# A change to a kernel

A Trainium2 kernel in Tile. Each change is traced through the code before it is run; then its result is given, and at the end why.

## The inputs

From the reference program:

~~~python
D_MODEL = 1024
BATCH = 1
SEQ = 512
DEPTH = 1
D_MIX = D_MODEL
SSM_WIDTH = D_MIX // 4
POOL_WIDTH = D_MIX // 4
ATT_WIDTH = D_MIX // 2
N_PROJ = SSM_WIDTH + POOL_WIDTH + 3 * ATT_WIDTH
SSM_GROUP = 16
SSM_GROUPS = SSM_WIDTH // SSM_GROUP
SSM_STATE = 64
SSM_DT_MIN = 1e-3
SSM_DT_MAX = 1e-1
POOL_WINDOWS = (2, 4, 8, 16)
POOL_GROUP = POOL_WIDTH // len(POOL_WINDOWS)
ATT_HEAD_DIM = 64
ATT_HEADS = ATT_WIDTH // ATT_HEAD_DIM
MOBA_BLOCK = 256
MOBA_TOPK = 3
MOBA_Q_CHUNK = 32
REL_BUCKETS = 32
REL_MAX_DIST = 128
MOE_GROUPS = 4
MOE_EXPERTS_PER_GROUP = 4
MOE_EXPERTS = MOE_GROUPS * MOE_EXPERTS_PER_GROUP
MOE_TOPK = 2
D_EXPERT = D_MODEL // 4
RMS_EPS = 1e-6
NEG_INF = -1e30
kernel_name = 'hybrid_s5_pool_moba_hmoe'
~~~

The reference program's inputs, by name, type and shape:

~~~text
x: float32 [1, 512, 1024]
rel_bias: float32 [32, 8]
norm1_g: float32 [1, 1024]
w_in: float32 [1, 1024, 2048]
ssm_a_re: float32 [1, 16, 64]
ssm_a_im: float32 [1, 16, 64]
ssm_log_dt: float32 [1, 16]
ssm_b_re: float32 [1, 16, 64, 16]
ssm_b_im: float32 [1, 16, 64, 16]
ssm_c_re: float32 [1, 16, 16, 64]
ssm_c_im: float32 [1, 16, 16, 64]
ssm_d: float32 [1, 256]
ssm_glu_w: float32 [1, 256, 256]
ssm_glu_b: float32 [1, 256]
pool_w: float32 [1, 4, 64, 64]
pool_b: float32 [1, 256]
pool_scale: float32 [1, 256]
w_out: float32 [1, 1024, 1024]
norm2_g: float32 [1, 1024]
moe_group_w: float32 [1, 1024, 4]
moe_group_b: float32 [1, 4]
moe_router_w: float32 [1, 4, 1024, 4]
moe_router_b: float32 [1, 4, 4]
moe_w_gate: float32 [1, 16, 1024, 256]
moe_w_up: float32 [1, 16, 1024, 256]
moe_w_down: float32 [1, 16, 256, 1024]
final_norm_g: float32 [1024]
~~~

## The kernel

This version passes the check below. Parts that the changes do not touch are left out, as marked.

~~~python
import math
from contextlib import ExitStack
import numpy as np
import concourse.bass as bass
import concourse.tile as tile
from concourse import bass_utils, mybir
F16 = mybir.dt.float16
F32 = mybir.dt.float32
I32 = mybir.dt.int32
U32 = mybir.dt.uint32
AF = mybir.ActivationFunctionType
ALU = mybir.AluOpType
AX = mybir.AxisListType
PSUM = bass.MemoryType.PSUM
DRAM = bass.MemoryType.DRAM
P = 128
D = 1024
S = 512
KD = D // P
NT = S // P
NPROJ = 2048
G = 16
GH = 8
NS = 64
H = 16
T = 8
NCH = S // T
HD = 64
NPAIR = 4
NB = 32
TW = 576
VW = TW + HD - 1
NE = 16
FE = 256
NEG = -1e30
EPS = 1e-6
SA = 16.0
SW = 256.0
ISC = 1.0 / (SA * SW)
PI = math.pi
CAPACITY = 96
STG = 5
LOW = -3.0e38
SP_COLS = 3 * GH + 4 * GH * H
C_ID = 0
C_TRI = P
C_IOTA = 2 * P
C_EBASE = C_IOTA + 4
C_EYE = C_EBASE + NE
C_W16 = C_EYE + H
C_WIN = C_W16 + NE
C_RC = C_WIN + 2
C_SPARE = C_RC + 32
C_TOK = C_SPARE + 2 * NT
C_ELIM = C_TOK + NT
C_COL = C_ELIM + NE
C_W = C_COL + P
LOG = None
OPT = dict(xg1=0, wr=6, dpc=0, fly=3, back=1, mtp=1, gu6=("xT",1), nxt=3, p15=("scatd",3), inflight=9, dpta=0.4, dpy=0, rawx=4, hold=(9,0,0), holdx=2, ux=0, load="b", rs=False, v0rank=2, v0pool=None, mr=0)
def _free(ap):
    n = 1
    for s in ap.shape[1:]:
        n *= s
    return n
def _bytes(ap):
    n = mybir.dt.size(ap.dtype)
    for s in ap.shape:
        n *= s
    return n
class _Engine:
    def __init__(self, flow, name, real, cost):
        self._flow, self._name, self._real, self._cost = flow, name, real, cost
    def __getattr__(self, op):
        f = getattr(self._real, op)
        def issue(*args, **kw):
            r = f(*args, **kw)
            out = kw["out"] if "out" in kw else args[0]
            self._flow.charge(self._name, op, *self._cost(op, out, args, kw))
            if LOG is not None:
                LOG.append((r.ins.name, self._name, op, self._flow.t))
            return r
        return issue
class Flow:
    GAP = 0.1
# ... lines 85 to 89 left out
        self.live = []
# ... lines 91 to 100 left out
        self.sp = _Engine(self, "sp", nc.sync, self._sp)
    @staticmethod
    def _pe(op, out, args, kw):
        n = _free(out)
        wide = mybir.dt.size(args[1].dtype) == 4
        if op == "transpose":
            t = n * (2 if wide else 1) / 2400
        else:
            t = max(n * 4, 480) / 2400 if wide else max(n, 60) / 2400
            if out.shape[0] <= 64:
                t *= 0.55
        return t + 0.003, None
    @staticmethod
    def _dve(op, out, args, kw):
        src = [x for x in list(args[1:]) + list(kw.values()) if hasattr(x, "shape")]
        n = max([_free(out)] + [_free(x) for x in src])
        ps = any(x.space == PSUM for x in [out] + src)
        fast = op in ("tensor_copy", "tensor_scalar") and not ps
        if op == "memset":
            return n / 1900 + 0.01, None
        if op == "reciprocal":
            n *= 6.1
        return (n * (0.5 if fast else 1.0) + (120 if ps else 65)) / 960, None
    def _act(self, op, out, args, kw):
        if op == "dma_start":
            return 0.06, _bytes(out) / 360e3
        t = (_free(args[1]) + 112) / 1200 + (0.09 if "bias" in kw or "accum_out" in kw else 0)
        f = args[2] if len(args) > 2 else None
        if f not in (None, AF.Copy, AF.Square) and f != self.table:
            self.table = f
            t += 1.28
        return t, None
    @staticmethod
    def _pool(op, out, args, kw):
        n = _free(out)
        if op == "indirect_dma_start":
            return 1.05, _bytes(kw["in_"]) / 360e3
        if op == "dma_start":
            return 1.0, _bytes(out) / 360e3
        if op == "tensor_tensor":
            return 0.1 + n * 0.0024, None
        if op == "memset":
            return 0.05 + n / 950, None
        return 0.1 + n * 0.0036, None
    @staticmethod
    def _sp(op, out, args, kw):
        return 0.06, _bytes(out) / 360e3
    def charge(self, eng, op, busy, dma):
        if eng != self.cur:
            self.t += self.GAP if self.cur == "pe" else 0.0
            self.cur = eng
        s = max(self.t, self.free.get(eng, 0.0))
        self.free[eng] = s + busy
        self.t = s + busy + (0.0 if eng == "pe" else self.GAP)
        if dma is not None:
            q = max(self.t + 1.2, self.free.get("dma", 0.0))
            self.free["dma"] = q + dma
            self.done = max(self.done, q + dma + 1.0)
    def sig(self, *names):
        self.sigs += [(n, False) for n in names]
    def sig_dma(self, *names):
        self.sigs += [(n, True) for n in names]
    def give(self, *toks):
        self.gives += [(k, False) for k in toks]
    def give_dma(self, *toks):
        self.gives += [(k, True) for k in toks]
    def tokens(self, name, n):
        self.tok.setdefault(name, []).extend([self.t] * n)
    def spawn(self, rank, gen):
        self.live.append([rank, gen, self.t, None])
    def _head(self, s):
        try:
            h = next(s[1])
        except StopIteration:
            return False
        s[3] = h if isinstance(h, tuple) else (h,)
        return True
# ... lines 178 to 234 left out
def hybrid_trunk_kernel(tc, a, out, cap=CAPACITY, dbg=None):
    nc = tc.nc
    ES = ExitStack
    CAP = cap
    NSLOT = NE * CAP
    NXT = OPT["nxt"]
    fl = Flow(nc)
    v, act, pe, pool, sp = fl.v, fl.act, fl.pe, fl.pool, fl.sp
    M = {}
    def dump(name, ap):
        if dbg is not None and name in dbg:
            nc.gpsimd.dma_start(dbg[name], ap)
# ... lines 247 to 249 left out
    dram = top.enter_context(tc.tile_pool(name="dram", bufs=1, space=DRAM))
    def pool_of(es, name, bufs=1, side="left"):
        return es.enter_context(tc.tile_pool(name=name, bufs=bufs, side=side, reuse_waits="tile"))
    x_scr = dram.tile([NSLOT + 2 * S, 2 * D], F16, name="x_scr")
    m_scr = dram.tile([NSLOT + 2 * S, 2], F32, name="m_scr")
    acc_scr = dram.tile([S + P, D], F32, name="acc_scr")
    kp_scr = dram.tile([H, G, 15 * H], F32, name="kp_scr")
    cov_scr = dram.tile([P, NE, NT], F32, name="cov_scr")
    t_scr = dram.tile([8, HD * (VW + 1)], F32, name="t_scr")
    phE, phP, phR, phQ, phA, phX = (ES() for _ in range(6))
    cst = pool_of(top, "cst")
    stage = pool_of(top, "stage", STG)
    bk = pool_of(phX, "bk")
    prep = pool_of(phP, "prep")
    GU = (("s0a", "s0b"), ("p4", "p5"), ("p0", "p1"), ("p8", "p9"), ("p10", "p11"), ("p2", "p7"), ("g6a", "g6b"))
    DN = ("s0d", "p6", "p12", "p13", "p3", "p14", "p15")
    def page(tag, shape, dt, name):
        src = M["s0"] if tag[0] == "s" else M["late"] if tag[0] == "g" else bk
        return src.tile(shape, dt, tag=tag, name=name)
    cpk = cst.tile([P, C_W], F32, name="cpk")
    ident = cpk[:, C_ID:C_ID + P]
    nhalf = cst.tile([P, 1], F32, name="nhalf")
    v.memset(nhalf, -0.5)
    hpi = cst.tile([P, 1], F32, name="hpi")
    v.memset(hpi, PI / 2)
    small = cst.tile([P, 6], F32, name="small")
    slot_i = cst.tile([P, NT, 2], I32, name="slot_i")
    cov = cst.tile([P, NE, NT], F32, name="cov")
    ss2 = cst.tile([P, NT, 2], F32, name="ss2")
    hot = cst.tile([P, NT, 2, NE], F16, name="hot")
    base16 = cst.tile([1, NE], F16, name="base16")
    tri16 = cst.tile([P, P], F16, name="tri16")
    one16 = cst.tile([P, P], F16, name="one16")
    zero = cst.tile([P, 512], F16, name="zero")
    cnt = cst.tile([P, 1], F32, name="cnt")
    flag = cst.tile([1, 1], I32, name="flag")
    psA = phA.enter_context(tc.tile_pool(name="psA", bufs=1, space=PSUM))
    BANKS = {"mm": 3, "at": 2, "tr": 2, "po": 1}
    for k_, n_ in BANKS.items():
        fl.tokens(k_, n_)
    def bank(tag, name):
        return psA.tile([P, 512], F32, tag=tag, name=name, bufs=BANKS[tag])
    gp_ = pool_of(phQ, "gp_", 1, "right")
    rw = gp_.tile([P, KD, 20], F32, name="rw")
    rbias = gp_.tile([P, 20], F32, name="rbias")
    pw_sb = gp_.tile([P, 2, P], F32, name="pw_sb")
    ap_ = pool_of(phE, "ap_", 1, "right")
    tb = ap_.tile([P, NPAIR, TW], F32, name="tb")
# ... lines 298 to 307 left out
    xs4 = cst.tile([P, 512], F32, name="xs4")
    xts = cst.tile([P, NXT, 2 * KD, CAP], F16, name="xts")
    PASSES = ((0, 0), (1, 0), (0, 1))
    def split(hi, lo, src, scale):
        act.activation(hi, src, AF.Copy, scale=scale)
        v.scalar_tensor_tensor(lo, src, scale, hi, ALU.mult, ALU.subtract)
    def split_steps(hi, lo, src, scale, on_pool, end):
        if on_pool:
            act.activation(src, src, AF.Copy, scale=scale)
            act.activation(hi, src, AF.Copy)
            yield "pool"
            pool.tensor_tensor(lo, src, hi, ALU.subtract)
        else:
            act.activation(hi, src, AF.Copy, scale=scale)
            yield "dve"
            v.scalar_tensor_tensor(lo, src, scale, hi, ALU.mult, ALU.subtract)
        end()
    def less_busy(margin):
        return fl.free.get("dve", 0.0) > max(fl.t, fl.free.get("pool", 0.0)) + margin
    g1 = gp_.tile([P, D], F32, tag="g", name="g1")
    spar = prep.tile([P, SP_COLS], F32, name="spar")
    sd = prep.tile([32, GH], F32, name="sd")
# ... lines 330 to 360 left out
    def stage_load(key, srcs, shape):
        st = stage.tile([P, 1024], F32, tag="stg", name="st_" + "_".join(str(k) for k in key))
        stv = st.rearrange("p (a b) -> p a b", a=shape[0])
        if len(srcs) == 1:
            sp.dma_start(stv, srcs[0])
        else:
            for i, p_ in enumerate(srcs):
                sp.dma_start(stv[:, i, :], p_)
        staged[key] = stv
        fl.sig_dma(key)
    UNITS = ("v0", "u", "q0", "k0", "p", "q1", "k1", "v1")
    COL0 = {"u": 0, "p": 256, "q0": 512, "q1": 768, "k0": 1024, "k1": 1280, "v0": 1536, "v1": 1792}
    def s_unit_loads():
        for i, u in enumerate(UNITS):
            src = a["w_in"][:, COL0[u]:COL0[u] + 256].rearrange("(k p) n -> p k n", p=P)
            for j in range(2):
                yield "sp", ((("xl", 1) if OPT["load"] in ("base", "c") else ("wl",0) if OPT["load"]=="a" and j and 0 else "wgo"),) if i == 0 else (("start", UNITS[i - 2]),) if i > 1 else (("xl", OPT["ux"]),), ("stg",)
                stage_load(("ld", u, j), [src[:, 4 * j:4 * j + 4, :]], [4, 256])
                if i == 0:
                    fl.sig(("wl", j))
    def staged_split(rank, key, hi, lo, on_pool, left, *sigs):
        def end():
            fl.give("stg")
            left[0] -= 1
            if not left[0]:
                fl.sig(*sigs)
        fl.spawn(rank, split_steps(hi, lo, staged.pop(key), SW, on_pool, end))
    def s_unit_splits():
        for i, u in enumerate(UNITS):
            left = [2]
            for j in range(2):
                yield "act", (("ld", u, j),) + (("rs",) if OPT["rs"] or i else ()), ("win",) if j == 0 else ()
                if j == 0:
                    wt[u] = page(f"p{12 + i % 2}", [P, 2, KD, 256], F16, "w_" + u)
                w = wt[u][:, :, 4 * j:4 * j + 4, :]
                staged_split(OPT["v0rank"] if i == 0 else 2, ("ld", u, j), w[:, 0], w[:, 1], less_busy(1.0) if i or OPT["v0pool"] is None else OPT["v0pool"], left, ("w", u))
    def s_norm1(t):
        yield "act", (("x", t), "g1") + (("cpk",) if OPT["load"] == "base" else ())
        junk = xs4.bitcast(F16)
        ss, ms, rs = (prep.tile([P, 1], F32, name=f"{n}{t}") for n in ("ss", "ms", "rs"))
# ... lines 401 to 416 left out
    def s_norm1_out(t, q, pt):
        yield "act"
        pv = pt.rearrange("p (i n) -> p i n", i=4)
        split(hT[0][:, q * 4:q * 4 + 4, t * P:(t + 1) * P],
              hT[1][:, q * 4:q * 4 + 4, t * P:(t + 1) * P], pv, SA)
        fl.give("tr")
        fl.sig(("hT", t, q))
    HT = tuple(("hT", t, q) for t in range(NT) for q in range(2))
    are, aim, ldt = (spar[:, i * GH:(i + 1) * GH] for i in range(3))
# ... lines 426 to 429 left out
    def sm():
        n_small[0] += 1
        return prep.tile([P, GH], F32, tag=f"sm{n_small[0]}", name=f"sm{n_small[0]}")
    def shaped(t, shape):
        n = 1
        for s_ in shape:
            n *= s_
        t = t[:, :n]
        if len(shape) == 2:
            t = t.rearrange("p (a b) -> p a b", a=shape[0])
        if len(shape) == 3:
            t = t.rearrange("p (a b c) -> p a b c", a=shape[0], b=shape[1])
        return t
    def cmul(rr, ii, ar, ai, br, bi, shape, neg=False):
        t_ = shaped(tmp_d, shape)
        v.tensor_tensor(t_, ai, bi, ALU.mult)
        v.tensor_tensor(rr, ar, br, ALU.mult)
        v.tensor_tensor(rr, rr, t_, ALU.subtract)
        v.tensor_tensor(t_, ai, br, ALU.mult)
        v.tensor_tensor(ii, ar, bi, ALU.mult)
        v.tensor_tensor(ii, ii, t_, ALU.add)
    def cmul_p(rr, ii, ar, ai, br, bi, shape, nai=None, nbi=None):
        t_ = shaped(tmp_p, shape)
        tt = pool.tensor_tensor
        tt(t_, ai, bi, ALU.mult)
        tt(rr, ar, br, ALU.mult)
        tt(rr, rr, t_, ALU.subtract)
        tt(t_, ai if nai is None else nai, br, ALU.mult)
        tt(ii, ar, bi if nbi is None else nbi, ALU.mult)
        tt(ii, ii, t_, ALU.add)
    def bc3(x2, n):
        return x2.unsqueeze(2).to_broadcast([P, GH, n])
    pw = prep.tile([P, 2, 9, GH], F32, name="pw")
    bb = prep.tile([P, 2, GH, H], F32, name="bb")
    eph = (s1a[:, 0:512].rearrange("p (g c) -> p g c", g=GH), s1b[:, 1152:1664].rearrange("p (g c) -> p g c", g=GH))
    epn = prep.tile([P, 2, GH, NCH], F32, name="epn")
    nrm2 = prep.tile([P, GH, NCH], F32, name="nrm2")
    r8t = prep.tile([P, GH, NCH], F32, name="r8t")
# ... lines 468 to 470 left out
    bbd = prep.tile([P, 2, GH, 2, H], F32, name="bbd")
    dk = prep.tile([32, GH, H], F32, name="dk")
# ... lines 473 to 528 left out
    def s_prep_b():
        def bj(x):
            return x.unsqueeze(2).to_broadcast([P, GH, T, H])
        def pj(r):
            return pw[:, r, 0:T, :].rearrange("p j g -> p g j").unsqueeze(3).to_broadcast([P, GH, T, H])
        t_ = shaped(tmp_d, [GH, T, H])
        for (r, x, y, op) in ((0, 0, 1, ALU.subtract), (1, 1, 0, ALU.add)):
# ... lines 536 to 538 left out
            bl = prep.tile([P, GH, T, H], F32, tag="bl", name=f"bl{r}")
# ... lines 540 to 559 left out
        for _ in range(3):
# ... lines 561 to 591 left out
    def s_prep_c():
# ... lines 593 to 596 left out
        ncim = prep.tile([P, GH, H], F32, name="ncim")
        npw = prep.tile([P, T + 1, GH], F32, name="npw")
        act.activation(ncim, cim, AF.Copy, scale=-1.0)
        act.activation(npw, pw[:, 1], AF.Copy, scale=-1.0)
        def gj(x, j0, j1):
            return x[:, j0:j1, :].rearrange("p j g -> p g j").unsqueeze(3).to_broadcast([P, GH, j1 - j0, H])
        def gh_(x, n):
            return x.unsqueeze(2).to_broadcast([P, GH, n, H])
# ... lines 605 to 620 left out
        kt = prep.tile([32, GH, T, H], F32, tag="bl", name="kt")
# ... lines 622 to 682 left out
    def s_clear():
        for r in range(0, NSLOT + 2 * S, P):
            yield "sp", ("zero", ("start", "k0"))
            sp.dma_start(x_scr[r:r + P, :].rearrange("p (j c) -> p j c", c=512),
                         zero.unsqueeze(1).to_broadcast([P, 4, 512]))
        yield "sp"
        sp.dma_start(acc_scr[S:S + P, :].rearrange("r (j c) -> r j c", c=256),
                     zero.bitcast(F32).unsqueeze(1).to_broadcast([P, 4, 256]))
        sp.dma_start(m_scr[0:NSLOT, :], a["meta0"])
# ... lines 692 to 705 left out
    def mm_chunks(lst, n=8):
        for i in range(0, len(lst), n):
            yield "pe"
            for f in lst[i:i + n]:
                f()
# ... lines 711 to 728 left out
    def u_out(q, pu):
        yield "act"
        act.activation(u_sb["t"][:, :, q * 2:q * 2 + 2, :].rearrange("p g j h -> p j g h"),
                       pu.rearrange("p (j g h) -> p j g h", j=2, g=G), AF.Copy, scale=ISC)
        fl.give("mm")
        fl.sig(("u", q))
    def unit_cm(w, u):
        for m in range(2):
            yield "pe", (), ("mm",)
            ps = bank("mm", f"ps_{u}{m}")
            lst = []
            for ip, (sh, sw_) in enumerate(PASSES):
                for k in range(KD):
                    lst.append(lambda sh=sh, sw_=sw_, k=k, ip=ip: pe.matmul(
                        ps, w[:, sw_, k, m * P:(m + 1) * P], hT[sh][:, k, :],
                        start=(ip == 0 and k == 0), stop=(ip == 2 and k == KD - 1)))
            yield from mm_chunks(lst, 6)
            fl.spawn(1, cm_out(ps, u, m))
    def cm_out(ps, u, m):
        yield "act", (), ("plp",) if u == "p" else ()
        if u[0] in "qk":
            b = int(u[1])
            i, sc = (0, ISC * HD ** -0.5) if u[0] == "q" else (1, ISC)
            act.activation(qk[b][:, i, m, :], ps, AF.Copy, scale=sc)
            fl.give("mm")
            fl.sig((u[0], 2 * b + m))
        else:
            yield from pool_out(ps, m)
    def unit_v(w, b):
        for t in range(NT):
            yield "pe", (("hT", t, 0), ("hT", t, 1)), ("mm",)
            ps = bank("mm", f"ps_v{b}{t}")
            lst = []
            for ip, (sh, sw_) in enumerate(PASSES):
                for k in range(KD):
                    lst.append(lambda sh=sh, sw_=sw_, k=k, ip=ip: pe.matmul(
                        ps[:, 0:256], hT[sh][:, k, t * P:(t + 1) * P], w[:, sw_, k, :],
                        start=(ip == 0 and k == 0), stop=(ip == 2 and k == KD - 1)))
            yield from mm_chunks(lst, 12)
            fl.spawn(1, v_out(ps, b, t))
    def v_out(ps, b, t):
        yield "act"
        act.activation(v_sb[:, t, b * 256:(b + 1) * 256], ps[:, 0:256], AF.Copy, scale=ISC)
        fl.give("mm")
        fl.sig(("v", b, t))
    def s_ssm():
        XT = {"wa": xs_[0], "wb": xs_[1], "zt": xs_[2], "U": xs_[3], "glw": xs4}
        def sw(shape, tag):
            n = "abcd"[:len(shape) - 1]
            return XT[tag].rearrange(f"p ({' '.join(n)}) -> p {' '.join(n)}",
                                     **{c: k for c, k in zip(n, shape[1:])})
        yield "pe", HT
        U = sw([P, G, NCH], "U")
# ... lines 782 to 819 left out
        L = NCH - 1
        sv = sw([P, 2, GH, NCH], "wb")
        def unwind(r, x, y, op):
            eng = v if r else pool
            yield "dve" if r else "pool"
            eng.memset(sv[:, r, :, 0:1], 0.0)
            t_ = zt[:, r]
            eng.tensor_tensor(sv[:, r, :, 1:], s_[:, 0, :, :L], epn[:, x, :, :L], ALU.mult)
            eng.tensor_tensor(t_[:, :, :L], s_[:, 1, :, :L], epn[:, y, :, :L], ALU.mult)
            eng.tensor_tensor(sv[:, r, :, 1:], sv[:, r, :, 1:], t_[:, :, :L], op)
            fl.sig(("sprev", r))
# ... lines 831 to 857 left out
        for q, py in enumerate(pys):
# ... lines 859 to 872 left out
        sig = sw([P, 2, S], "wb")
# ... lines 874 to 893 left out
    PAD = 16
    def pool_out(ps, m):
        pp = scr_a[:, 0:528]
        sa = scr_a[:, 528:1056]
# ... lines 898 to 901 left out
        def add(o, x, y):
            pool.tensor_tensor(o, x, y, ALU.add)
# ... lines 904 to 942 left out
    def s_attend(tiles):
        while tiles:
            m, hp = tiles.pop(0)
            W = P * (m + 1)
            for b in range(2):
                qt = 2 * m + b
                yield "pe", (("q", hp), ("k", hp), "tb"), ("at",) if b else ("at", "pts")
                if b == 0:
                    pts = ap_.tile([P, NT, 2, P], F32, tag="pts", name=f"pts{m}_{hp}", bufs=2)
# ... lines 952 to 958 left out
                one = lambda n: ap_.tile([P, 1], F32, tag=n, name=f"{n}{m}_{hp}_{b}", bufs=4)
                yield "dve", (), ("pr",)
                pr = ap_.tile([P, S], F32, tag="pr", name=f"pr{m}_{hp}_{b}", bufs=3)
# ... lines 962 to 992 left out
    ATT = tuple(("att", m, hp) for m in range(NT) for hp in range(NPAIR))
    wo_t, x2_t, R_ = {}, {}, {}
    def s_wo_loads():
        for nh in range(2):
            cols = slice(nh * 512, (nh + 1) * 512)
            for kk in range(4):
                need = ((("att", NT - 1, 1),) if kk < 2 else (("lde", 3, 0, 1),)) if nh else (("start", "q1"),)
                yield "sp", need, ("stg",)
                rows = a["w_out"][kk * 256:(kk + 1) * 256, cols]
                if kk == 0:
                    src = rows.rearrange("(g q h) n -> q g h n", q=2, h=H)
                    stage_load(("ldo", nh, kk), [src[0], src[1]], [2, 512])
                else:
                    stage_load(("ldo", nh, kk), [rows.rearrange("(k p) n -> p k n", p=P)], [2, 512])
    def s_wo_splits():
        half = tuple(("att", m, hp) for m in range(NT) for hp in range(2))
        free = {(0, 0): ("cl", ("pool", 0), ("pool", 1), "bv"), (0, 1): (), (1, 0): half, (1, 1): ("wo_a",)}
        tags = {(0, 0): "p2", (0, 1): "p3", (1, 0): "p7", (1, 1): "p2"}
        for nh in range(2):
            for kk in range(4):
                kh = kk // 2
                yield "act", (("ldo", nh, kk),) + free[nh, kh]
                if kk % 2 == 0:
                    wo_t[nh, kh] = page(tags[nh, kh], [P, 2, 4, 512], F16, f"wo{nh}_{kh}")
                w = wo_t[nh, kh][:, :, 2 * (kk % 2):2 * (kk % 2) + 2, :]
                staged_split(2, ("ldo", nh, kk), w[:, 0], w[:, 1], less_busy(1.0), [1], ("wo", nh, kk))
    g2_t = {}
    def s_wo_rest():
        yield "sp", ("ssm",)
        for t in range(NT):
# ... lines 1023 to 1025 left out
            if t == 0:
                g2_t["g"] = gp_.tile([P, D], F32, tag="g", name="g2")
# ... lines 1028 to 1062 left out
    def x2_out(m, nh, px):
        yield "dve", (("xr", m), "rest")
        xs = x2_t[m][:, nh * 512:(nh + 1) * 512]
        v.scalar_tensor_tensor(xs, px, ISC, xs, ALU.mult, ALU.add)
        fl.give("mm")
        fl.sig(("x2", m, nh))
        yield "act"
        act.activation(xs4, xs, AF.Square, accum_out=ss2[:, m, nh:nh + 1])
        fl.sig(("ssq", m, nh))
    def s_norm2(m):
        yield "pool", ("R", ("x2", m, 0)), ("R",)
        xg = M["R"].tile([P, D], F32, tag="xg", name=f"xg{m}", bufs=3)
        hl = M["R"].tile([P, D], F32, tag="hl", name="hl") if m == NT - 1 else x2_t[m]
        hl = hl.bitcast(F16).rearrange("p (a b) -> p a b", a=2)
        R = R_[m] = {"xg": xg, "hl": hl}
        pool.tensor_tensor(xg[:, 0:512], x2_t[m][:, 0:512], g2_t["g"][:, 0:512], ALU.mult)
        fl.sig(("xg", m, 0))
        for nh in range(2):
# ... lines 1081 to 1084 left out
            if nh == 0:
                h2T = R["h2T"] = M["R"].tile([P, KD, P], F32, tag="h2T", name=f"h2T{m}")
# ... lines 1087 to 1095 left out
    F_ = {}
    pads = cst.tile([P, 4 * NT], F32, name="pads")
    mt_ = cst.tile([P, NT, 2, 2], F32, name="mt_")
    def scatter(m, dst, src, i):
        pool.memset(pads[:, len(scat):len(scat) + 1], 0.0)
        ins = pool.indirect_dma_start(
            out=dst[:, :], out_offset=bass.IndirectOffsetOnAxis(ap=slot_i[:, m, i:i + 1], axis=0),
            in_=src, in_offset=None)
        for o_ in scat:
            tc.declare_no_dep(ins.ins, o_.ins, reason="rows are distinct")
        scat.append(ins)
    def s_route(m):
        xg, hl, h2T = (R_[m][k] for k in ("xg", "hl", "h2T"))
        if m == 0:
            M["sm"] = M["R"].tile([P, NT, 192], F32, name="sm_r")
            M["sel"] = M["R"].tile([P, NT, CAP], F16, name="sel")
        used = [0]
        def R(n, w_):
            used[0] += w_
            F_[n] = M["sm"][:, :, used[0] - w_:used[0]]
            return M["sm"][:, m, used[0] - w_:used[0]]
        yield "pool", (("ssq", m, 0), ("ssq", m, 1))
        ms, rs, rs16 = R("ms", 1), R("rs", 1), R("rs16", 1)
        pool.tensor_tensor(ms, ss2[:, m, 0:1], ss2[:, m, 1:2], ALU.add)
        pool.tensor_scalar(ms, ms, 1.0 / D, EPS, ALU.mult, ALU.add)
        pool.tensor_tensor(rs, ms, nhalf, ALU.pow)
        pool.tensor_scalar(rs16, rs, SA, None, ALU.mult)
        fl.spawn(3, hl_out(m, hl, xg, rs16))
        yield "pe", (("h2T", m, 0), ("h2T", m, 1)), ("at",)
# ... lines 1125 to 1128 left out
        if m == NT - 1:
            fl.sig("logits")
        w4, w16 = cpk[:, C_IOTA:C_IOTA + 4], cpk[:, C_W16:C_W16 + NE]
        yield "dve"
        lg = R("lg", 20)
        v.scalar_tensor_tensor(lg, pl_[:, 0:20], rs, rbias, ALU.mult, ALU.add)
        fl.give("at")
        gm, kg, mg = R("gm", 1), R("kg", 4), R("mg", 4)
        yield "dve"
        v.tensor_reduce(gm, lg[:, 0:4], AX.X, ALU.max)
        yield "dve"
        v.scalar_tensor_tensor(kg, lg[:, 0:4], gm, w4, ALU.is_equal, ALU.mult)
        gk, ms16, m8 = R("gk", 1), R("ms16", 16), R("m8", 8)
        yield "dve"
        v.tensor_reduce(gk, kg, AX.X, ALU.max)
        yield "dve"
        v.tensor_scalar(mg, kg, gk, -1.0, ALU.is_equal, ALU.add)
        yield "dve"
        v.scalar_tensor_tensor(ms16.rearrange("p (g e) -> p g e", g=4),
# ... lines 1148 to 1151 left out
        k1, k2, kk1, kk2 = R("k1", 16), R("k2", 16), R("kk1", 1), R("kk2", 1)
        oh1, oh2 = hot[:, m, 0, :], hot[:, m, 1, :]
        yield "dve"
        v.scalar_tensor_tensor(k1, ms16, m8[:, 0:1], w16, ALU.is_equal, ALU.mult)
        v.scalar_tensor_tensor(k2, ms16, m8[:, 1:2], w16, ALU.is_equal, ALU.mult)
        yield "dve"
        v.tensor_reduce(kk1, k1, AX.X, ALU.max)
        yield "dve"
        v.tensor_scalar(oh1, k1, kk1, None, ALU.is_equal)
        yield "dve"
        v.scalar_tensor_tensor(k2, oh1, -100.0, k2, ALU.mult, ALU.add)
        yield "dve"
        v.tensor_reduce(kk2, k2, AX.X, ALU.max)
        yield "dve"
        v.tensor_scalar(oh2, k2, kk2, None, ALU.is_equal)
        fl.sig(("hot", m))
        fl.t += OPT["dpc"]
        yield "pe", tuple(("hot", i) for i in range(m)), ("at",)
        pc = bank("at", f"pc{m}")
        pe.matmul(pc[:, 0:NE], one16[0:1, :], base16, start=True, stop=False)
        for t in range(m + 1):
            for i in range(2):
                pe.matmul(pc[:, 0:NE], tri16 if t == m else one16, hot[:, t, i, :], start=False,
                          stop=(t == m and i == 1))
        if m < NT - 1:
            yield "dve"
        ok, sl, jk, sv = R("ok", 16), R("sl", 16), R("jk", 32), R("sv", 2)
        jk = jk.rearrange("p (i e) -> p i e", i=2)
        v.tensor_tensor(ok, pc[:, 0:NE], cpk[:, C_ELIM:C_ELIM + NE], ALU.is_ge)
        yield "dve"
        v.scalar_tensor_tensor(sl, ok, 8192.0, pc[:, 0:NE], ALU.mult, ALU.add)
# ... lines 1183 to 1185 left out
        v.tensor_tensor(first, oh1[:, 0:1], oh2[:, 0:1], ALU.add)
        v.scalar_tensor_tensor(M["sel"][:, m], cpk[:, C_COL:C_COL + CAP], sl[:, 0:1],
                           first.to_broadcast([P, CAP]), ALU.is_equal, ALU.mult)
        fl.spawn(0, s_gather(m, hl))
        yield "dve"
        v.tensor_tensor(jk, hot[:, m], sl.unsqueeze(1).to_broadcast([P, 2, NE]), ALU.mult)
        yield "dve"
        v.tensor_reduce(sv, jk, AX.X, ALU.add)
        yield "dve"
        v.tensor_tensor(slot_i[:, m, :], sv, cpk[:, C_SPARE + 2 * m:C_SPARE + 2 * m + 2], ALU.min)
        if m == NT - 1:
            fl.spawn(0, s_count())
        yield "pool", (("hl", m),)
        for i in range(2):
            scatter(m, x_scr, hl.rearrange("p a b -> p (a b)"), i)
        fl.sig_dma(("scatd", m))
        fl.sig(("scat", m))
        dump(f"slot_{m}", slot_i[:, m, :])
    def s_count():
        yield "pe", (), ("at",)
        pc = bank("at", "pcnt")
        for i in range(NT):
            for j in range(2):
                pe.matmul(pc[:, 0:NE], one16, hot[:, i, j, :], start=(i == 0 and j == 0),
                          stop=(i == NT - 1 and j == 1))
        yield "dve"
# ... lines 1212 to 1216 left out
    def s_gather(m, hl):
# ... lines 1218 to 1222 left out
        for c in range(2 * KD):
            pe.matmul(M["gb"][c // 4][:, (c % 4) * CAP:(c % 4 + 1) * CAP], flat[:, c * P:(c + 1) * P],
                      M["sel"][:, m], start=(m == 0 and c % 4 == 0), stop=(m == NT - 1 and c % 4 == 3))
        fl.sig(("gather", m))
        if m == NT - 1:
            xT = xT_[0] = expert_in(0)
            for i, b in enumerate(M["gb"]):
                yield "dve" if i % 2 else "act"
                (v.tensor_copy if i % 2 else act.copy)(xT[:, 4 * i:4 * i + 4, :],
                                                       b[:, 0:4 * CAP].rearrange("p (c n) -> p c n", c=4))
            fl.give("mm", "mm", "mm", "po")
            fl.sig(("xT", 0))
    def expert_in(e):
        return xts[:, e % NXT, :, 0:CAP]
    def s_gates():
        lg, gm, m8, ok = (F_[n] for n in ("lg", "gm", "m8", "ok"))
        ge, gs, dn, co = (M["sm"][:, :, a_:b_] for a_, b_ in ((150, 155), (155, 156), (156, 157), (160, 192)))
        co = co.rearrange("p t (i e) -> p t i e", i=2)
        yield "dve"
        v.tensor_tensor(ge[:, :, 0:4], lg[:, :, 0:4], gm.to_broadcast([P, NT, 4]), ALU.subtract)
        v.tensor_tensor(ge[:, :, 4:5], m8[:, :, 1:2], m8[:, :, 0:1], ALU.subtract)
        v.tensor_copy(mt_[:, :, :, 0], cpk[:, C_TOK:C_TOK + NT].unsqueeze(2).to_broadcast([P, NT, 2]))
        yield "act"
        act.activation(ge, ge, AF.Exp)
# ... lines 1247 to 1253 left out
        yield "dve"
        v.tensor_tensor(co, hot, mt_[:, :, :, 1:2].to_broadcast([P, NT, 2, NE]), ALU.mult)
        v.tensor_tensor(co[:, :, 0], co[:, :, 0], co[:, :, 1], ALU.add)
        v.tensor_tensor(cov.rearrange("p e t -> p t e"), co[:, :, 0], ok, ALU.mult)
        fl.sig("routed")
    def s_meta_out():
        for m in range(NT):
            yield "pool"
            for i in range(2):
                scatter(m, m_scr, mt_[:, m, i, :], i)
        fl.sig_dma("meta")
    def hl_out(m, hl, xg, rs16):
        def cols(t):
            return t.rearrange("p (k c) -> p k c", k=KD)
        src = xg.rearrange("p (c k) -> p k c", k=KD)
        if m < NT - 1:
            yield "act", (("acc", m),)
            act.activation(cols(hl[:, 0]), src, AF.Copy, scale=rs16)
            yield "dve"
            v.scalar_tensor_tensor(cols(hl[:, 1]), src, rs16, cols(hl[:, 0]), ALU.mult, ALU.subtract)
        else:
            yield "act", (("h2T", m, 0), ("h2T", m, 1))
# ... lines 1276 to 1279 left out
            yield "pool", (("scat", m - 1),)
            pool.tensor_tensor(lo[:, 0:3], src[:, 0:3], hi[:, 0:3], ALU.subtract)
            yield "dve"
            v.tensor_tensor(lo[:, 3:], src[:, 3:], hi[:, 3:], ALU.subtract)
        fl.give("R")
        fl.sig(("hl", m))
    def s_acc():
        for m in range(NT):
            yield "sp", (("x2", m, 0), ("x2", m, 1))
            sp.dma_start(acc_scr[m * P:(m + 1) * P, :], x2_t[m])
            fl.sig_dma(("acc", m))
    we = {}
    RAW = (5,)
    GU_FREE = ("prep", "s1", ("end", "v1"), "ATT", ("wo_end", 1), ("wo_end", 1), OPT["gu6"])
    DN_FREE = ("prep", "s1", ("end", "k1"), ("end", "v1"), ("wo_end", 0), ("gather", 1), OPT["p15"])
    def source(e, i, j):
        if i < 2:
            w = a[("moe_w_gate", "moe_w_up")[i]][e]
            return w.rearrange("(p k) f -> p k f", k=KD)[:, 4 * j:4 * j + 4, :]
        return a["moe_w_down"][e].rearrange("(p k) n -> p k n", k=2)[:, j:j + 1, :]
    def s_raw_loads():
        for e, i in ((5, 2), (5, 0), (5, 1)):
            yield "sp", ((DN_FREE if i == 2 else GU_FREE)[e],) + ((("xTi", OPT["rawx"]),) if i < 2 else ())
            if i == 0:
                we[e, 0] = [page(t, [P, 4, 2 * FE], F32, f"gu{e}_{k}") for k, t in enumerate(GU[e])]
            if i == 2:
                we[e, 1] = page(DN[e], [P, 2, D], F32, f"dn{e}")
            for j in range(2):
                dst = we[e, 1][:, j:j + 1, :] if i == 2 else we[e, 0][j][:, :, i * FE:(i + 1) * FE]
                sp.dma_start(dst, source(e, i, j))
            fl.sig_dma(("we", e, i))
    def weights():
        for e in range(NE):
            if e not in RAW:
                for i in ((2, 0, 1) if e in (3, 4, 5) else (0, 1, 2)):
                    yield e, i
    def s_exp_loads():
        fl.tokens("fly", OPT["fly"])
        for e, i in weights():
            for j in range(2):
                need = ("ring",) if e < 8 else (("dstart", e - 7),)
                if (e, i, j) >= OPT["hold"] and e < 8:
                    need += (("xTi", OPT["holdx"]),)
                if e == 3 and i < 2:
                    need += (("ldo", 1, 1 + 2 * i),)
                yield "sp", need, ("stg", "fly")
                stage_load(("lde", e, i, j), [source(e, i, j)], [1, D] if i == 2 else [4, FE])
                fl.give_dma("fly")
    def s_exp_splits():
        for e, i in weights():
            n, free, end = (len(DN), DN_FREE, "dend") if i == 2 else (len(GU), GU_FREE, "dstart")
            left = [2]
            for j in range(2):
                yield "act", (("lde", e, i, j), free[e] if e < n else (end, e - n))
                if i == 0 and j == 0:
                    we[e, 0] = [page(t, [P, KD, 2 * FE], F16, f"gu{e}_{k}") for k, t in enumerate(GU[e % n])]
                if i == 2 and j == 0:
                    we[e, 1] = page(DN[e % n], [P, 2, 2, D], F16, f"dn{e}")
                if i < 2:
                    w = [t[:, 4 * j:4 * j + 4, i * FE:(i + 1) * FE] for t in we[e, 0]]
                else:
                    w = [we[e, 1][:, k, j:j + 1, :] for k in range(2)]
                staged_split(8, ("lde", e, i, j), w[0], w[1], e < 8 and less_busy(1.0), left, ("we", e, i))
    B = {}
    def s_xt():
        fl.tokens("xT", NXT - 1)
        for e in range(1, NE):
            yield "sp", tuple(("scatd", m) for m in range(NT)), ("xT",)
            xT_[e] = expert_in(e)
            sp.dma_start_transpose(xT_[e], x_scr[e * CAP:(e + 1) * CAP, :])
            fl.sig(("xTi", e))
            fl.sig_dma(("xT", e))
    def s_gate_up():
        for e in range(NE):
            if e in RAW:
                yield "dve", (("xT", e),)
                xf = B["ex"].tile([P, KD, CAP], F32, tag="xf", name=f"xf{e}", bufs=1)
                v.tensor_tensor(xf, xT_[e][:, 0:KD], xT_[e][:, KD:], ALU.add)
            yield "pe", (("xT", e), ("we", e, 0), ("we", e, 1)), ("pg",)
            gu = we[e, 0]
            pg = B["ps"].tile([P, 512], F32, tag="pg", name=f"pg{e}", bufs=2)
            if e in RAW:
                for k in range(KD):
                    if k == 4:
                        yield "pe"
                    pe.matmul(pg[0:CAP, :], xf[:, k, :], gu[k // 4][:, k % 4, :],
                              start=(k == 0), stop=(k == KD - 1))
            i = 0
            for (sh, sw_) in () if e in RAW else PASSES:
                if i:
                    yield "pe"
                for k in range(KD):
                    pe.matmul(pg[0:CAP, :], xT_[e][:, sh * KD + k, :], gu[sw_][:, k, :],
                              start=(i == 0), stop=(i == 3 * KD - 1))
                    i += 1
            fl.give("xT")
            fl.spawn(0, s_down(e, pg))
    def s_down(e, pg):
        ex_p, ps = B["ex"], B["ps"]
        yield "act", (), ("ex",)
        si = xs4[:, (e % 2) * FE:(e % 2 + 1) * FE]
        sc = 1.0 / SA if e in RAW else ISC
        act.activation(si[0:CAP, :], pg[0:CAP, 0:FE], AF.Silu, scale=sc)
        yield "dve"
        ac = si
        v.scalar_tensor_tensor(ac[0:CAP, :], pg[0:CAP, FE:2 * FE], sc, si[0:CAP, :], ALU.mult, ALU.mult)
        fl.give("pg")
        fl.t += OPT["dpta"]
        yield "pe", (), ("pta",)
        pt = ps.tile([P, 512], F32, tag="pta", name=f"pta{e}", bufs=2)
        acv = ac.rearrange("p (c k) -> p k c", k=2)
        for k in range(2):
            pe.transpose(pt[:, k * CAP:(k + 1) * CAP], acv[0:CAP, k, :], ident[0:CAP, 0:CAP])
        yield "act"
        aT = ex_p.tile([P, 2, 2, CAP], F16, tag="aT", name=f"aT{e}")
        ptv = pt[:, 0:2 * CAP].rearrange("p (k c) -> p k c", k=2)
        if e in RAW:
            aT = aT.rearrange("p a k c -> p (a k c)").bitcast(F32).rearrange("p (k c) -> p k c", k=2)
# ... lines 1398 to 1401 left out
        fl.t += OPT["dpy"]
        yield "pe", (("we", e, 2),), ("py", "py", "ys")
        fl.sig(("dstart", e))
        ys = ex_p.tile([P, D], F32, tag="ys", name=f"ys{e}")
        dn_ = we[e, 1]
        for nh in range(2):
            if nh:
                yield "pe"
            py = ps.tile([P, 512], F32, tag="py", name=f"py{e}_{nh}", bufs=4)
            if e in RAW:
                for k in range(2):
                    pe.matmul(py[0:CAP, :], aT[:, k, :], dn_[:, k, nh * 512:(nh + 1) * 512],
                              start=(k == 0), stop=(k == 1))
            i = 0
            for (sh, sw_) in () if e in RAW else PASSES:
                for k in range(2):
                    pe.matmul(py[0:CAP, :], aT[:, sh, k, :], dn_[:, sw_, k, nh * 512:(nh + 1) * 512],
                              start=(i == 0), stop=(i == 5))
                    i += 1
            fl.spawn(0, y_out(e, nh, py, ys))
        fl.give("ex")
        fl.sig(("dend", e))
    def s_meta():
        yield "pool" if OPT["mtp"] else "sp", ("meta", "B")
        mt = B["ex"].tile([P, NE, 2], F32, tag="mt", name="mt", bufs=1)
        (pool if OPT["mtp"] else sp).dma_start(mt[0:CAP], m_scr[0:NSLOT, :].rearrange("(e c) w -> c e w", c=CAP))
        fl.sig_dma("mt")
        yield "dve", ("mt",)
        B["tok"] = B["ex"].tile([P, NE], I32, tag="tok", name="tok", bufs=1)
        B["cw"] = B["ex"].tile([P, NE], F32, tag="cw", name="cw", bufs=1)
        v.tensor_copy(B["tok"][0:CAP], mt[0:CAP, :, 0])
        v.tensor_scalar(B["cw"][0:CAP], mt[0:CAP, :, 1], ISC, None, ALU.mult)
        fl.sig("cw")
        yield "sp", (("lde", NE - 1, 2, 1),), ("stg",)
        B["gf"] = stage.tile([P, D], F32, tag="stg", name="gf")
        sp.dma_start(B["gf"], a["final_norm_g"].to_broadcast([P, D]))
    def y_out(e, nh, py, ys):
        o_ = ys[0:CAP, nh * 512:(nh + 1) * 512]
        if nh == 0:
            yield "dve", ("cw",)
            v.tensor_scalar(o_, py[0:CAP, :], B["cw"][0:CAP, e:e + 1], None, ALU.mult)
            fl.give("py")
            fl.sig(("y0", e))
        else:
            yield "act", (("y0", e), "cw")
            act.activation(o_, py[0:CAP, :], AF.Copy, scale=B["cw"][0:CAP, e:e + 1])
            fl.give("py")
            yield "pool"
            pool.indirect_dma_start(
                out=acc_scr[:, :], out_offset=bass.IndirectOffsetOnAxis(ap=B["tok"][0:CAP, e:e + 1], axis=0),
                in_=ys[0:CAP, :], in_offset=None, compute_op=ALU.add)
            fl.give("ys")
    phB, ph0 = ES(), ES()
    def s_memory():
        yield "mem", ("dm", "epn", "sprev")
        phP.close()
        M["s0"] = pool_of(ph0, "s0")
        fl.sig("prep", "ring")
        yield "mem", ("ssm", ("end", "u"))
        fl.sig("s1")
        yield "mem", ATT
        phE.close()
        M["R"] = pool_of(phR, "R", 1, "right")
        fl.sig("R", "ATT")
        yield "mem", ("routed", ("xT", 0))
        if OPT["back"]:
            fl.t = fl.ev["xT", 0]
        phR.close()
        phQ.close()
        phA.close()
        M["late"] = pool_of(phB, "late", 1, "right")
        B["ex"] = pool_of(phB, "ex", 2, "right")
        B["ps"] = phB.enter_context(tc.tile_pool(name="psB", bufs=1, space=PSUM, reuse_waits="tile"))
        for k_, n in (("pg", 2), ("pta", 2), ("py", 4), ("ex", 2), ("ys", 2)):
            fl.tokens(k_, n)
        fl.sig("B")
    tiles = [(m, hp) for m in range(NT) for hp in range(2)] + [(m, hp) for m in range(NT) for hp in range(2, 4)]
# ... lines 1479 to 1491 left out
    for _ in range(3):
# ... lines 1493 to 1512 left out
    v, act, pe, pool, sp = nc.vector, nc.scalar, nc.tensor, nc.gpsimd, nc.sync
    def rstd(pl, src, name, junk):
        ss = pl.tile([P, 1], F32, name="ss" + name)
        act.activation(junk, src, AF.Square, accum_out=ss)
        ms = pl.tile([P, 1], F32, name="ms" + name)
        pool.tensor_scalar(ms, ss, 1.0 / D, EPS, ALU.mult, ALU.add)
        rs = pl.tile([P, 1], F32, name="rs" + name)
        pool.tensor_tensor(rs, ms, nhalf, ALU.pow)
        return rs
    rv = nc.values_load(flag[:1, :1], min_val=0, max_val=S)
    with tc.If(rv > CAP):
        with tc.tile_pool(name="fb", bufs=1) as fb, tc.tile_pool(name="psF", bufs=2, space=PSUM) as psF:
            sp.dma_start(cov_scr, cov)
            hTf = fb.tile([P, KD, S], F32, name="hTf")
            hf = fb.tile([P, 2 * D], F16, name="hf")
            hs = fb.tile([P, D], F32, name="hs")
            for t in range(NT):
                pool.indirect_dma_start(
                    out=hf, out_offset=None, in_=x_scr[:, :],
                    in_offset=bass.IndirectOffsetOnAxis(ap=slot_i[:, t, 0:1], axis=0))
                v.tensor_tensor(hs, hf[:, 0:D], hf[:, D:], ALU.add)
                v.tensor_scalar(hs, hs, 1.0 / SA, None, ALU.mult)
                for k in range(KD):
                    pt = psF.tile([P, 512], F32, tag="pf", name=f"pf{t}_{k}")
                    pe.transpose(pt[:, 0:P], hs[:, k * P:(k + 1) * P], ident)
                    v.tensor_copy(hTf[:, k, t * P:(t + 1) * P], pt[:, 0:P])
            xaf = fb.tile([P, NT, D], F32, name="xaf")
            for t in range(NT):
                sp.dma_start(xaf[:, t, :], acc_scr[t * P:(t + 1) * P, :])
            wgf = fb.tile([P, 2, KD, FE], F32, name="wgf")
            wdf = fb.tile([P, 2, D], F32, name="wdf")
            cvf = fb.tile([P, NT], F32, name="cvf")
            sgf = fb.tile([P, S], F32, name="sgf")
            aTf = fb.tile([P, 2, S], F32, name="aTf")
            with tc.For_i(0, NE, 1) as ei:
                for i, nm in enumerate(("moe_w_gate", "moe_w_up")):
                    sp.dma_start(wgf[:, i], a[nm][bass.ds(ei, 1)].rearrange("o (p k) f -> p (o k) f", p=P))
                sp.dma_start(wdf, a["moe_w_down"][bass.ds(ei, 1)].rearrange("o (k p) n -> p (o k) n", p=P))
                sp.dma_start(cvf, cov_scr[:, bass.ds(ei, 1), :].rearrange("p o t -> p (o t)"))
                for f in range(2):
                    pgs = []
                    for i in range(2):
                        pg = psF.tile([P, 512], F32, tag=f"pg{i}", name=f"pgf{f}_{i}")
                        for k in range(KD):
                            pe.matmul(pg, wgf[:, i, k, f * P:(f + 1) * P], hTf[:, k, :],
                                      start=(k == 0), stop=(k == KD - 1))
                        pgs.append(pg)
                    act.activation(sgf, pgs[0], AF.Silu)
                    v.tensor_tensor(aTf[:, f, :], pgs[1], sgf, ALU.mult)
                for t in range(NT):
                    for nh in range(2):
                        py = psF.tile([P, 512], F32, tag="pf", name=f"pyf{t}_{nh}")
                        for f in range(2):
                            pe.matmul(py, aTf[:, f, t * P:(t + 1) * P], wdf[:, f, nh * 512:(nh + 1) * 512],
                                      start=(f == 0), stop=(f == 1))
                        xs = xaf[:, t, nh * 512:(nh + 1) * 512]
                        v.scalar_tensor_tensor(xs, py, cvf[:, t:t + 1], xs, ALU.mult, ALU.add)
            for t in range(NT):
                sp.dma_start(acc_scr[t * P:(t + 1) * P, :], xaf[:, t, :])
    with tc.tile_pool(name="fin", bufs=NT) as fin:
        for t in range(NT):
            xt = fin.tile([P, D], F32, tag="xt", name=f"xt{t}")
            sp.dma_start(xt, acc_scr[t * P:(t + 1) * P, :])
            jf = fin.tile([P, D], F16, tag="jf2", name=f"jf2_{t}")
            rs = rstd(fin, xt, f"z{t}", jf)
            v.scalar_tensor_tensor(xt, xt, rs, B["gf"], ALU.mult, ALU.mult)
            sp.dma_start(out[t * P:(t + 1) * P, :], xt)
    top.close()
def _buckets(rel):
    n = np.maximum(rel, 0)
    nf = np.maximum(n, 1).astype(np.float32)
    large = 16 + (np.log(nf / np.float32(16)) / np.float32(math.log(8.0)) * np.float32(16)).astype(np.int32)
    large = np.minimum(large, NB - 1)
    return np.where(n < 16, n, large)
def layouts(i, cap=CAPACITY):
    f = {k: np.asarray(x) for k, x in i.items()}
    r = {"x": f["x"].reshape(S, D), "rel_bias": f["rel_bias"],
         "norm1_g": f["norm1_g"].reshape(1, D), "norm2_g": f["norm2_g"].reshape(1, D),
         "final_norm_g": f["final_norm_g"].reshape(1, D),
         "w_in": f["w_in"].reshape(D, NPROJ), "w_out": f["w_out"].reshape(D, D),
         "moe_w_gate": f["moe_w_gate"].reshape(NE, D, FE), "moe_w_up": f["moe_w_up"].reshape(NE, D, FE),
         "moe_w_down": f["moe_w_down"].reshape(NE, FE, D)}
    def gpp(x):
        return x.reshape(GH, 2, NS).transpose(1, 2, 0).reshape(P, GH)
    def gph(x):
        return x.reshape(GH, 2, NS, H).transpose(1, 2, 0, 3).reshape(P, GH * H)
# ... lines 1599 to 1624 left out
    c[0:32, C_EYE:C_EYE + H] = np.tile(np.eye(H), (2, 1))
    c[:, C_SPARE:C_SPARE + 2 * NT] = NE * cap + np.arange(2 * S).reshape(2 * NT, P).T
    c[:, C_COL:C_COL + P] = np.arange(P)
    c[:, C_ELIM:C_ELIM + NE] = cap * (np.arange(NE) + 1)
    c[:, C_TOK:C_TOK + NT] = np.arange(S).reshape(NT, P).T
    c[:, C_W16:C_W16 + NE] = NE - np.arange(NE)
    for g, win in enumerate((2, 4, 8, 16)):
        rows = slice((g % 2) * 64, (g % 2) * 64 + 64)
        c[rows, C_WIN + g // 2] = 1.0 / win
        c[rows, C_RC + (g // 2) * 16:C_RC + (g // 2) * 16 + 16] = 1.0 / np.minimum(np.arange(16) + 1, win)
    r["cpk"] = c
    r["meta0"] = np.stack([S + np.arange(NE * cap) % cap, np.zeros(NE * cap)], axis=1).astype(np.float32)
    oh = np.zeros((NB + 1, VW), np.float32)
# ... lines 1638 to 1641 left out
def kernel(**inputs):
# ... lines 1643 to 1646 left out
    for name, x in layouts(inputs).items():
        arrays[f"in_{name}_dram"] = x
        aps[name] = nc.dram_tensor(f"in_{name}_dram", x.shape, mybir.dt.from_np(x.dtype), kind="ExternalInput").ap()
    out = nc.dram_tensor("out_0_dram", (1, S, D), F32, kind="ExternalOutput").ap()
# ... lines 1651 to 1655 left out
~~~

## The check

Each version is built for the chip and then run in the instruction-level simulator with its race detector on. The run must end, and the outputs must be finite and agree with the reference within bounds. A version can fail by a data race, a semaphore race, a deadlock, NaN or inf, wrong values, a read of memory that it has not written, or a refusal by the build. The simulator fills memory that was never written with NaN and refuses most reads of bytes that still belong to an earlier tile. Tile gives a tile its slot at its first write; tiles of one tag take their slots in the order in which the code first writes them, while other ready work may be reordered; a deadlock over slots is found when the kernel is built. The race detector takes semaphore waits and drains, with what follows from them, as order. Queue order serves between TensorE's matmuls and transposes, except in the row-tile case below; on another engine it does not order a compute instruction's write after an earlier compute instruction's read, whatever the distance. It also counts as data races, when nothing orders them, two engines on one PSUM bank and 32-partition quadrant, reads included; two matmuls from different row tiles of one tiling mode into one bank and quadrant; and two Pool instructions in which different Q7 cores both read or both write the same 16 partitions, the cores being counted from each operand's start partition. A wait on an engine's compute instruction covers its earlier compute instructions. Most reads of SBUF or PSUM bytes last written under another tensor's name are refused, padding included.

## Change 1, to the kernel above

~~~diff
--- before.py
+++ after.py
@@ -1432,9 +1432,36 @@
         v.tensor_copy(B["tok"][0:CAP], mt[0:CAP, :, 0])
         v.tensor_scalar(B["cw"][0:CAP], mt[0:CAP, :, 1], ISC, None, ALU.mult)
         fl.sig("cw")
+        for t in range(NT):
+            yield "dve", (("dstart", 5),)
+            if t == 0:
+                hot_e = B["ex"].tile([P, KD, CAP], F32, tag="xf", name="hot_e", bufs=1)
+                B["hot"] = hot_e.rearrange("p k c -> p (k c)")
+            v.tensor_scalar(B["hot"][0:CAP, t * P:(t + 1) * P], cpk[0:CAP, C_COL:C_COL + P],
+                            mt[0:CAP, NE - 1, 0:1], -float(t * P), ALU.subtract, ALU.is_equal)
+        fl.sig("hot_e")
         yield "sp", (("lde", NE - 1, 2, 1),), ("stg",)
         B["gf"] = stage.tile([P, D], F32, tag="stg", name="gf")
         sp.dma_start(B["gf"], a["final_norm_g"].to_broadcast([P, D]))
+        for t in range(NT):
+            yield "sp", (("y1", NE - 2),), ("stg",)
+            xt[t] = stage.tile([P, D], F32, tag="stg", name=f"xt{t}")
+            sp.dma_start(xt[t], acc_scr[t * P:(t + 1) * P, :])
+            fl.sig_dma(("xt", t))
+    xt = {}
+    def s_last(ys):
+        for t in range(NT):
+            for nh in range(2):
+                yield "pe", ("hot_e",) + ((("y0", NE - 1),) if nh == 0 else (("y1", NE - 1),)), ("py",)
+                pf = B["ps"].tile([P, 512], F32, tag="py", name=f"pf{t}_{nh}", bufs=4)
+                pe.matmul(pf, B["hot"][0:CAP, t * P:(t + 1) * P], ys[0:CAP, nh * 512:(nh + 1) * 512],
+                          start=True, stop=True)
+                fl.spawn(0, last_sum(t, nh, pf))
+    def last_sum(t, nh, pf):
+        yield "dve", (("xt", t),)
+        xs = xt[t][:, nh * 512:(nh + 1) * 512]
+        v.tensor_tensor(xs, pf, xs, ALU.add)
+        fl.give("py")
     def y_out(e, nh, py, ys):
         o_ = ys[0:CAP, nh * 512:(nh + 1) * 512]
         if nh == 0:
@@ -1446,11 +1473,16 @@
             yield "act", (("y0", e), "cw")
             act.activation(o_, py[0:CAP, :], AF.Copy, scale=B["cw"][0:CAP, e:e + 1])
             fl.give("py")
+            if e == NE - 1:
+                fl.sig(("y1", e))
+                fl.spawn(0, s_last(ys))
+                return
             yield "pool"
             pool.indirect_dma_start(
                 out=acc_scr[:, :], out_offset=bass.IndirectOffsetOnAxis(ap=B["tok"][0:CAP, e:e + 1], axis=0),
                 in_=ys[0:CAP, :], in_offset=None, compute_op=ALU.add)
             fl.give("ys")
+            fl.sig(("y1", e))
     phB, ph0 = ES(), ES()
     def s_memory():
         yield "mem", ("dm", "epn", "sprev")
@@ -1536,9 +1568,6 @@
                     pt = psF.tile([P, 512], F32, tag="pf", name=f"pf{t}_{k}")
                     pe.transpose(pt[:, 0:P], hs[:, k * P:(k + 1) * P], ident)
                     v.tensor_copy(hTf[:, k, t * P:(t + 1) * P], pt[:, 0:P])
-            xaf = fb.tile([P, NT, D], F32, name="xaf")
-            for t in range(NT):
-                sp.dma_start(xaf[:, t, :], acc_scr[t * P:(t + 1) * P, :])
             wgf = fb.tile([P, 2, KD, FE], F32, name="wgf")
             wdf = fb.tile([P, 2, D], F32, name="wdf")
             cvf = fb.tile([P, NT], F32, name="cvf")
@@ -1565,18 +1594,14 @@
                         for f in range(2):
                             pe.matmul(py, aTf[:, f, t * P:(t + 1) * P], wdf[:, f, nh * 512:(nh + 1) * 512],
                                       start=(f == 0), stop=(f == 1))
-                        xs = xaf[:, t, nh * 512:(nh + 1) * 512]
+                        xs = xt[t][:, nh * 512:(nh + 1) * 512]
                         v.scalar_tensor_tensor(xs, py, cvf[:, t:t + 1], xs, ALU.mult, ALU.add)
-            for t in range(NT):
-                sp.dma_start(acc_scr[t * P:(t + 1) * P, :], xaf[:, t, :])
     with tc.tile_pool(name="fin", bufs=NT) as fin:
         for t in range(NT):
-            xt = fin.tile([P, D], F32, tag="xt", name=f"xt{t}")
-            sp.dma_start(xt, acc_scr[t * P:(t + 1) * P, :])
             jf = fin.tile([P, D], F16, tag="jf2", name=f"jf2_{t}")
-            rs = rstd(fin, xt, f"z{t}", jf)
-            v.scalar_tensor_tensor(xt, xt, rs, B["gf"], ALU.mult, ALU.mult)
-            sp.dma_start(out[t * P:(t + 1) * P, :], xt)
+            rs = rstd(fin, xt[t], f"z{t}", jf)
+            v.scalar_tensor_tensor(xt[t], xt[t], rs, B["gf"], ALU.mult, ALU.mult)
+            sp.dma_start(out[t * P:(t + 1) * P, :], xt[t])
     top.close()
 def _buckets(rel):
     n = np.maximum(rel, 0)
~~~

### Trace

1. Hunks in order.
 - `s_meta`: four DVE writes build `hot_e` (pool `ex`, tag `xf`, bufs=1, [128, 8, 96] F32). Four SP loads bring `acc_scr` rows into `xt[t]` (pool `stage`, tag `stg`, 5 slots), after `("y1", 14)`.
 - `s_last`, `last_sum`: eight F32 matmuls into `py` banks (4) and eight DVE adds into `xt[t]`.
 - `y_out`: expert 15 returns before its scatter and spawns `s_last`; other experts signal `("y1", e)`.
 - Fallback: `xaf`, its loads and its stores go; `xt[t]` takes the sums.
 - Tail: the reload of `acc_scr` goes; `xt[t]` is normalised and stored.

2. One-hot arithmetic. `v.tensor_scalar(..., cpk col, mt[0:CAP, NE - 1, 0:1], -float(t * P), ALU.subtract, ALU.is_equal)` gives (c − tok) == −128t, so c + 128t == tok. With t=0 and tok=5, only column 5 is set; the immediate is −0.0, and 0 equals it numerically. With t=2 and tok=300, column 44 is set; with t=3 and tok=511, column 127. Do empty slots hit a column? `meta0` gives them 512 + slot % 96, so 512 to 607. At t=3 they would need columns 128 to 223, and `cpk[0:CAP, C_COL:C_COL + P]` holds 0 to 127. All values are far below 2^24, so the fp32 ALU is exact.

3. Operands of that instruction: `cpk` and `mt` are both F32 SBUF, starting at partition 0, with 96 partitions; the pointer scalar is [96, 1]. `mt[0:CAP]` is filled by the metadata DMA, and the generator has already passed `yield "dve", ("mt",)`. Columns 0 to 511 of 768 are written in four pieces before `fl.sig("hot_e")`, and the matmuls read only those columns.

4. Slot of `hot_e`: is `xf5` still in use? Tag `xf` has one slot, and `RAW = (5,)` means one earlier tile. `("dstart", 5)` is signalled in `s_down(5)`, which is spawned after all eight matmuls that read `xf5`. The later tile is thus first written after the earlier tile's last reader is issued. Shapes are equal, so the pool does not grow. Nothing feeding `dstart 5` needs `hot_e`: the generator's earlier output `cw` is signalled before the loop. No cycle.

5. Stage slots. `STG = 5`. Expert loads take `stg`, and every split returns one in `end()`. `gf` waits for `("lde", 15, 2, 1)`, the last weight load, and takes one slot; `xt0` to `xt3` take four, for a total of five, kept until the tail. Does anything want a sixth? The `w_out` loads precede: expert 3's gate loads need `("ldo", 1, 1)` and its up loads `("ldo", 1, 3)`. The raw loads use `bk` pages. The splits returning the four slots depend on page reuse (`dend`, `dstart`) and not on `xt`. The supply closes exactly.

6. Contents of `xt[t]` at load. The load is written after `("y1", 14)`, signalled after the scatter-add of expert 14. Could the scatter of 13 be written later? There are two `ys` tokens: when expert 14 takes one, at most 13 is still out, so 0 to 12 are written. Experts 13 and 14 use the same chain (DVE, ACT, Pool at rank 0), and 13 starts one expert earlier. The picking code in `run` is left out, so strict order rests on readiness time; 13 is ready earlier on all three steps. Tile sees the full-range write `out=acc_scr[:, :]` against the row reads and waits on the DMA's completion, which is what the Trainium skill requires of a DMA reading another's output. The `s_acc` stores also come earlier.

7. The removed scatter. Expert 15's `ys` is now read by PE instead of the Pool DMA. `s_last` starts after the ACT half is written, and the DVE half precedes it through `("y0", 15)`; both halves of rows 0 to 95 are written. Expert 15's `ys` token is never returned: who would want it? Expert 15 is the last taker, so nobody. The `return` ends the generator, and `_head` handles `StopIteration`.

8. Matmul. `lhsT` is `hot[0:96, 128 cols]`, rhs is `ys[0:96, 512 cols]`, both F32; the output is [128, 512] F32, 2048 bytes, one bank. `start=True, stop=True` opens and closes each group in its own bank. Trips: (t=0, nh=0) gives ys columns 0:512 to rows 0 to 127; (1, 1) gives columns 512:1024 to rows 128 to 255; (3, 1) rows 384 to 511. A zero times NaN would poison a row: empty slots read zeroed `x_scr` and get weight 0, so `ys` is finite. Within one expert tokens are distinct, so each output row receives one addend.

9. `py` banks. There are four tokens; expert 15's two return in `y_out` before or as `s_last` is spawned. Eight matmuls take one each and `last_sum` returns one each. The first writes follow `py15_1`, whose matmuls precede `y1`. `last_sum` waits on `("xt", t)`, which needs only expert 14, so no circle forms. Tile orders PE write against DVE read per bank.

10. `v.tensor_tensor(xs, pf, xs, ALU.add)` has one PSUM input and one SBUF input, within the skill's limit of one PSUM tensor. In-place at identical addresses is safe elementwise. Each half of `xt[t]` is touched once.

11. Names. `xt = {}` is bound in the enclosing function before any generator runs, and `s_meta` only subscripts it. An earlier use of `xt` in left-out lines cannot be judged. `v` is rebound to `nc.vector` only after the run. `pf{t}_{nh}` matches fallback names `pf{t}_{k}` for k=0, 1, in another pool closed or opened at another time; printed lines show no rule refusing this, and it remains an unknown.

12. Fallback and tail. `cov` holds only overflowed weights (`co * ok`), so adding it onto `xt[t]` after expert 15's add counts each contribution once. `stage` belongs to `top`, closed last, so the slots survive the `If`. `rstd` reads `xt[t]`, then the product with `B["gf"]` is stored to `out`; Tile carries the dependencies from the adds. `fin` shrinks by 16 KiB per partition and `fb` by 16 KiB.

13. Weighing. The riskiest new access is the load of `acc_scr` into `xt[t]`; `yield "sp", (("y1", NE - 2),), ("stg",)` together with the tracked write of `acc_scr` closes it. Small doubts remain over the repeated `pf` names and the unseen picking order of 13 and 14. No fault was established, so the forecast is that the version passes.

Verdict before the run: it passes the check (chance of passing: 82 in 100).

### Result

The version passed the check.

## Why change 1 passed

A near version deadlocked:

~~~text
DeadlockException: Deadlock detected!
Tile xf5_3336 (needed by I-3337, InstTensorTensor from kernel.py::76) is waiting for a slot of tag 'xf' of pool 'ex' (bufs=1); all of that tag's slots are held by hot_e_3228.
Tile st_lde_9_0_1_3358 (needed by I-3359, InstDMACopy from kernel.py::76) is waiting for a slot of tag 'stg' of pool 'stage' (bufs=5); all of that tag's slots are held by st_lde_8_1_0_3265, st_lde_8_1_1_3296, st_lde_8_2_0_3310, st_lde_8_2_1_3333, st_lde_9_0_0_3354.
If the tiles on a line above must be live at the same time, raise bufs= for their tag or give some of them another tag.
  line 1676, in kernel: with tile.TileContext(nc) as tc:
~~~

From that version to this one:

~~~diff
--- before.py
+++ after.py
@@ -1434,5 +1434,5 @@
         fl.sig("cw")
         for t in range(NT):
-            yield "dve", (("we", 5, 1),)
+            yield "dve", (("dstart", 5),)
             if t == 0:
                 hot_e = B["ex"].tile([P, KD, CAP], F32, tag="xf", name="hot_e", bufs=1)
~~~

The easiest place to break was tag `xf`, with `bufs=1`, in pool `ex`. It serves both `xf5`, expert 5's summed input, and `hot_e`, which is read only by `s_last` after expert 15's `y_out`. Tile gives the slot at first write, in code order, so `hot_e` must be written after `xf5` and after its readers.

`yield "dve", (("dstart", 5),)` enforces that. `s_down(5)` is spawned after the eight matmuls on `xf5`, and `("dstart", 5)` is signalled inside it.

The near version waited on `("we", 5, 1)`, which `s_raw_loads` signals for expert 5's up weights. That signal does not depend on `s_gate_up` having reached expert 5. The message shows the result: `xf5_3336`, needed by I-3337, waits while `hot_e_3228` holds the only slot. `hot_e` cannot be released before expert 15 is done, and expert 15 follows expert 5, so the wait is circular.

The `stg` line (`st_lde_9_0_1_3358`, with loads of experts 8 and 9 holding all five slots) is likely a consequence; the message does not say what holds up the splits that would release those loads. The deciding rule, slots at first write in code order, comes from the check's statement; the message confirms it. The build found the cycle, so no program reached a chip.

The trace in hindsight. No step's conclusion proved false here. Step 9's reason that `("xt", t)` "needs only expert 14" is too narrow: in `s_meta` those loads also follow `gf`, which waits for `("lde", 15, 2, 1)`, and need `stg` slots that the last splits return; step 5 covers this, and no circle follows. Step 4 decided it: it placed the first write of `hot_e` after the eight `xf5` matmuls and checked that nothing before `("dstart", 5)` needs `hot_e`. Step 5's count of five held `stg` slots (`gf` and four `xt`) also recounts.

The pass settles step 11's doubt about repeated `pf` names for the build, and step 6's about the order of experts 13 and 14 on the schedule built. Step 6 rested on the picking code in `run`, which is left out, so its readiness argument was a guess. Whether the fallback block was entered in the check is not shown.

To carry over. When a new long-lived tile borrows a single-slot tag, check that the signal before its first write follows the earlier tile's last reader, not merely the arrival of some related data.
